# A change to a kernel

A Trainium2 kernel in Tile. Each change is traced through the code before it is run; then its result is given, and at the end why.

## The inputs

From the reference program:

~~~python
D_MODEL = 1024
BATCH = 1
SEQ = 512
DEPTH = 2
RW_HEADS = 8
RW_HEAD_DIM = 64
RW_WIDTH = RW_HEADS * RW_HEAD_DIM
RW_DECAY_RANK = 64
RW_ICLR_RANK = 64
RW_GATE_RANK = 128
RW_COLS = 3 * RW_WIDTH + RW_DECAY_RANK + RW_ICLR_RANK + RW_GATE_RANK
RW_GN_EPS = 64e-5
RET_HEADS = 4
RET_QK_DIM = 64
RET_V_DIM = 128
RET_QK_WIDTH = RET_HEADS * RET_QK_DIM
RET_V_WIDTH = RET_HEADS * RET_V_DIM
RET_COLS = 2 * RET_QK_WIDTH + 2 * RET_V_WIDTH
RET_CHUNK = 128
ROPE_BASE = 10000.0
SG_GROUPS = 4
SG_CHUNK = 128
SG_WIDTH = 512
SG_GROUP_DIM = SG_WIDTH // SG_GROUPS
SG_COLS = 2 * SG_WIDTH
N_BRANCH = 3
BRANCH_WIDTH = 512
GATE_COLS = N_BRANCH * D_MODEL
IN_COLS = RW_COLS + RET_COLS + SG_COLS + GATE_COLS
D_FF = 2816
CONV_WIDTH = 3
EPS = 1e-6
kernel_name = "hybrid_rwkv7_retention_sgu_gated_merge"
~~~

The reference program's inputs, by name, type and shape:

~~~text
x: float32 [1, 512, 1024]
norm1_g: float32 [2, 1024]
w_in: float32 [2, 1024, 7424]
rw_mu: float32 [2, 1792]
rw_w0: float32 [2, 512]
rw_w_up: float32 [2, 64, 512]
rw_a0: float32 [2, 512]
rw_a_up: float32 [2, 64, 512]
rw_g_up: float32 [2, 128, 512]
rw_k_k: float32 [2, 512]
rw_k_a: float32 [2, 512]
rw_r_k: float32 [2, 8, 64]
rw_lnx_g: float32 [2, 8, 64]
rw_lnx_b: float32 [2, 8, 64]
sg_ln_g: float32 [2, 512]
sg_ln_b: float32 [2, 512]
sg_w_s: float32 [2, 4, 128, 128]
sg_b: float32 [2, 4, 128]
w_branch: float32 [2, 3, 512, 1024]
w_out: float32 [2, 1024, 1024]
norm2_g: float32 [2, 1024]
ffn_w_up: float32 [2, 1024, 5632]
ffn_conv_w: float32 [2, 3, 5632]
ffn_conv_b: float32 [2, 5632]
ffn_w_down: float32 [2, 2816, 1024]
final_g: float32 [1024]
~~~

## The kernel

This version passes the check below. Parts that the changes do not touch are left out, as marked.

~~~python
import math
from contextlib import ExitStack, nullcontext, suppress
import numpy as np
import concourse.bass as bass
from concourse import mybir
F32 = mybir.dt.float32
F32R = mybir.dt.float32r
AF = mybir.ActivationFunctionType
ALU = mybir.AluOpType
AX = mybir.AxisListType
ADD, SUB, MUL, POW, MAX = ALU.add, ALU.subtract, ALU.mult, ALU.pow, ALU.max
L = 2
D = 1024
S = 512
NC = 4
NFF = 22
DFF = 2816
RWC, RETC, SGC = 1792, 1536, 1024
NU, NR, NFP = 31, 16, 39
FIRST = (12, 4, 0, 8)
FILL = (36, 2, 1)
KEPT = 6
SEQ = "0 H 0 S 0 U S U S 0 S 0 0 S 2 2 Y 0 0 2 1 2 1 2 1 2 1 2 1 2 1 1 1"
NRAW = 3
RING = 4096
AHEAD = {None: 2, "p": 4, "r": 3, "f": 3, "u": 5, "q": 4}
DEEP = 6
EXP_HALF = math.exp(-0.5)
PC = {}
# ... lines 30 to 34 left out
NPC = _o
CC = {}
# ... lines 37 to 40 left out
NCC = _o
class Emit:
    def __init__(self, ctx, tc, a, plan=None):
# ... lines 44 to 47 left out
        tp = lambda n, b, **k: ctx.enter_context(tc.tile_pool(name=n, bufs=b, **k))
        self.pp = tp("pp", 6)
        self.cp = tp("cp", 1)
        self.wp = tp("wp", 2)
# ... lines 52 to 55 left out
        self.ps = tp("ps", 4, space=bass.MemoryType.PSUM)
        self.dp = tp("dp", 1, space=bass.MemoryType.DRAM)
        self.cnt = 0
    def nm(self, s):
        self.cnt += 1
        return f"{s}_{self.cnt}"
    def u(self, shape=(128, 512), dt=F32, n="u"):
        return self.up.tile(list(shape), dt, name=self.nm(n), tag="u")
    def acc(self, shape=(128, 512)):
        return self.pa.tile(list(shape), F32, name=self.nm("acc"), tag="acc")
    def sm(self, shape=(128, 512)):
        return self.ps.tile(list(shape), F32, name=self.nm("sm"), tag="sm")
    def small(self, shape, n="s", bufs=None):
        kw = {} if bufs is None else {"bufs": bufs}
        return self.sp.tile(list(shape), F32, name=self.nm(n), tag=n, **kw)
    def rw(self, shape, n, bufs):
        return self.rwp.tile(list(shape), F32, name=self.nm(n), tag=n, bufs=bufs)
    def r(self, shape=(128, 512), dt=F32, n="r"):
        return self.rg.tile(list(shape), dt, name=self.nm(n), tag="r")
    def unit(self, name, l, i, c0, n=512):
        at = len(self.used)
        self.used.append((name, l, i, c0, n, self.pool))
        if self.plan is None:
            self.load(self.used[at])
            self.part(self.used[at])
            return self.parts.pop()
        assert self.plan[at] == self.used[at]
        done = 0
        while self.npart < len(self.plan):
            u = self.plan[self.npart]
            if u[5] == "p" and done > 1 and self.npart > at:
                break
            done += 1
            if self.npart > at and (self.npart - at > AHEAD[u[5]] or u[5] == "f" and self.fp is None):
                break
            while self.nraw < len(self.plan) and self.nraw < self.npart + (DEEP if self.plan[self.nraw][5] == "q" else NRAW):
                self.load(self.plan[self.nraw])
            self.part(u)
        return self.parts.pop(0)
    def kept(self, i):
        if self.keep:
            self.tc.keep_in_program_order(i)
    def load(self, u):
        name, l, i, c0, n, _ = u
        raw = self.u(n="wr") if u[5] == "q" and self.nraw % 2 else self.wp.tile([128, 512], F32, name=self.nm("wr"), tag="wr", bufs=NRAW)
        src = self.tsum[(l, *i)] if name == "tsum" else self.a[name][l, i]
        with self.tc.high_priority():
            self.kept(self.nc.sync.dma_start(raw[:, :n], src[:, c0:c0 + n]))
        self.raws.append(raw)
        self.nraw += 1
    def part(self, u):
        raw, n, pool = self.raws.pop(0), u[4], u[5]
        self.turn = (self.turn + 1) % 5 if pool in ("p", "q") else 4
        if pool is None or self.turn < 3:
            hi, lo = [self.wp.tile([128, 512], F32R, name=self.nm(t), tag=t, bufs=3) for t in ("wh", "wl")]
        else:
            hi, lo = [{"f": self.f, "r": self.r, "u": self.u, "p": self.u, "q": self.u}[pool](dt=F32R, n=t) for t in ("sh", "sl")]
        with self.tc.high_priority() if pool in (None, "p", "q") else nullcontext():
            self.kept(self.nc.scalar.copy(hi[:, :n], raw[:, :n]))
            self.kept(self.nc.vector.tensor_tensor(lo[:, :n], raw[:, :n], hi[:, :n], op=SUB))
        self.parts.append((hi, lo))
        self.npart += 1
    def split(self, src, al=None):
        al = al or self.u
        hi, lo = al(dt=F32R, n="hi"), al(dt=F32R, n="lo")
        self.nc.scalar.copy(hi, src)
        self.nc.vector.tensor_tensor(lo, src, hi, op=SUB)
        return hi, lo
    def mm3(self, ps, w, x, start, stop, **kw):
        (wh, wl), (xh, xl) = w, x
        def mm(*x, **y):
            i = self.nc.tensor.matmul(*x, **y, **kw)
            if self.pin:
                self.tc.keep_in_program_order(i)
        mm(ps, wh, xl, start=start, stop=False)
        mm(ps, wh, xh, start=False, stop=False)
        mm(ps, wl, xh, start=False, stop=stop)
    def matF(self, ps, w, xs):
        for _ in self.matFg(ps, w, xs):
            pass
    def matFg(self, ps, w, xs):
        K = len(xs)
        for k0 in range(0, K, 4):
            nk = min(4, K - k0)
            hi, lo = self.unit(*w[:3], w[3] + k0 * 128, nk * 128)
            for j in range(nk):
                k = k0 + j
                sl = slice(j * 128, j * 128 + 128)
                self.mm3(ps, (hi[:, sl], lo[:, sl]), xs[k], k == 0, k == K - 1)
            yield
    def colF(self, l, idx):
        ps = self.acc()
        self.matF(ps, ("wall", l, idx, 0), self.h)
        return ps
    def supK(self, l, idx):
        pss = [self.acc() for _ in range(NC)]
        for k in range(8):
            w = self.unit("wall", l, idx + k // 2, k % 2 * 512)
            xh, xl = self.h[k]
            for c in range(NC):
                cs = slice(c * 128, c * 128 + 128)
                self.mm3(pss[c], (xh[:, cs], xl[:, cs]), w, k == 0, k == 7)
            if k < 7:
                yield
        return pss
    def supT(self, l, idx):
        w = [self.unit("wall", l, idx + k // 2, k % 2 * 512) for k in range(8)]
        for c in range(NC):
            ps = self.acc()
            for k in range(8):
                (wh, wl), (xh, xl) = w[k], self.h[k]
                xh, xl = xh[:, c * 128:c * 128 + 128], xl[:, c * 128:c * 128 + 128]
                self.mm3(ps, (xh, xl), (wh, wl), k == 0, k == 7)
            yield c, ps
    def norm_z(self, st, xj, gname):
        g = self.p(gname, len(st["z"]))
        hi, lo = self.u(dt=F32R, n="hi"), self.u(dt=F32R, n="lo")
        self.kept(self.nc.scalar.activation(hi, xj, AF.Copy, scale=g))
        self.kept(self.nc.vector.scalar_tensor_tensor(lo, xj, g, hi, op0=MUL, op1=SUB))
        st["z"].append((hi, lo))
    def norm_sq(self, st, xj):
        sq = self.u(n="sq")
        self.kept(self.nc.scalar.activation(sq, xj, AF.Square))
        if st["acc"] is not None:
            self.kept(self.nc.vector.tensor_tensor(sq, st["acc"], sq, op=ADD))
        st["acc"] = sq
    def turned(self, o, T, t, q):
        self.nc.vector.transpose(T.rearrange("p (f j d) -> p j f d", j=4, d=32), t.rearrange("p (j f d) -> p j f d", j=4, d=32))
        d = self.trip(T, q)
        for f in range(4):
            q.dma_start(o[32 * f:32 * f + 32, :].rearrange("d (a x) -> d a x", a=4), d[:, f * 128:f * 128 + 128].rearrange("(a d) x -> d a x", d=32))
    def trip(self, t, q):
        d = self.dp.tile([128, 512], F32, name=self.nm("tr"))
        q.dma_start(d, t)
        return d
    def sums(self, l):
        P, V, po = self.nc.gpsimd, self.nc.vector, self.tc.keep_in_program_order
        for q in range(NFF // 2):
            b = [self.pp.tile([128, 512], F32, name=self.nm("pre"), tag="pre") for _ in range(4)]
            for i, t in enumerate(b):
                po(P.dma_start(t, self.a["wdt"][l - 1, 2 * q + i // 2][:, i % 2 * 512:i % 2 * 512 + 512]))
            yield
            for p, o, x, op in ((7, 3, 1, SUB), (5, 1, 0, SUB), (6, 0, 3, ADD), (4, 2, 0, SUB)):
                po(V.tensor_tensor(b[o], b[o], b[x], op=op))
                self.tsum[l, q, p] = self.dp.tile([128, 512], F32, name=self.nm("ts"))
                po(P.dma_start(self.tsum[l, q, p], b[o]))
                if p == 5:
                    yield
            yield
    def presum(self, l, ok=True):
        if ok and l == L - 1:
            next(self.sum, None)
    def norm_new(self):
        return {"z": [], "acc": None}
    def norm_stats(self, st):
        nc = self.nc
        pt = self.sm((128, 4))
        for c in range(NC):
            self.tc.keep_in_program_order(nc.tensor.matmul(pt[:, c:c + 1], st["acc"][:, c * 128:c * 128 + 128], self.c("ones")[:, 0:1], start=True, stop=True))
        ms = self.small((128, 4), "ms")
        nc.vector.tensor_scalar(ms, pt, 1.0 / D, 1e-6, op0=MUL, op1=ADD)
        self.rsT = self.small((128, 4), "rs")
        nc.gpsimd.tensor_tensor(self.rsT, ms, self.c("mhalf")[:, 0:4], op=POW)
    def norm_rows(self):
        pb = self.sm()
        for c in range(NC):
            self.tc.keep_in_program_order(self.nc.tensor.transpose(pb[:, c * 128:c * 128 + 128], self.rsT[:, c:c + 1].to_broadcast([128, 128]), self.c("ident")))
        self.rsF = self.small((128, 512), "rsF", bufs=1)
        self.nc.scalar.copy(self.rsF, pb)
    def norm_bcast(self, st, cols):
        nc, po = self.nc, self.tc.keep_in_program_order
# ... lines 227 to 231 left out
        nc.scalar.activation(rms, pb, AF.Sqrt, scale=1.0 / D, bias=self.c("eps"))
        self.rsF = self.small((128, 512), "rsF", bufs=1)
        for c in range(NC):
            cs = slice(c * 128, c * 128 + 128)
            nc.vector.reciprocal(self.rsF[:, cs], rms[:, cs])
        if cols:
            t = self.u((128, 4, 4, 32), n="rst")
            nc.vector.transpose(t.rearrange("p c b r -> p (c b r)"), self.rsF)
            self.rsT = self.small((128, 4), "rs")
            for b in range(4):
                nc.gpsimd.tensor_copy(self.rsT[32 * b:32 * b + 32, :], t[32 * b:32 * b + 32, :, b, 0])
    def firstK(self, st):
        self.h, self.pin = st["z"], True
        pss = [self.acc() for _ in FIRST]
        for k in range(8):
            if k == 6:
                self.norm_stats(st)
            elif k == 7:
                self.norm_rows()
            hi, lo = self.unit("wk0", 0, k, 0)
            for i, ps in enumerate(pss):
                s = slice(i * 128, i * 128 + 128)
                self.mm3(ps, (hi[:, s], lo[:, s]), self.h[k], k == 0, k == 7)
        self.pin = False
        return pss
    def firstF(self, l, ids, st, at):
        self.h = st["z"]
        pss = [self.acc() for _ in ids]
        gs = [self.matFg(ps, ("wall", l, i, 0), self.h) for ps, i in zip(pss, ids)]
        self.pin = True
        for i, g in enumerate(gs + gs):
            if i == at:
                self.norm_bcast(st, l and ids[0] == 12)
            next(g)
        self.pin = False
        return pss
    def c(self, n):
        i = list(CC).index(n)
        end = list(CC.values())[i + 1] if i + 1 < len(CC) else NCC
        return self.con[:, CC[n]:end]
    def p(self, n, j):
        return self.pc[:, PC[n] + j:PC[n] + j + 1]
    def run(self):
        nc, tc, a, V = self.nc, self.tc, self.a, self.nc.vector
        self.con = self.cp.tile([128, NCC], F32, name="con")
        self.tsum = {}
        self.rst = self.cp.tile([128, 512], F32, name="rst")
        self.bonesR = self.cp.tile([128, 128], F32R, name="bonesR")
        self.ones = self.cp.tile([128, 128], F32R, name="ones")
        V.memset(self.rst, 1.0)
        wu = self.acc()
        for i in range(5):
            nc.tensor.matmul(wu[:, 0:256], self.rst[:, 0:128], self.rst[:, 256:512], start=True, stop=True)
        self.pc = self.sp.tile([128, 64], F32, name="g1", tag="g1", bufs=1)
        st = self.norm_new()
        xs = [self.u(n="x") for _ in range(8)]
        self.keep = True
        with tc.high_priority():
            tc.keep_in_program_order(nc.scalar.dma_start(self.pc[:, 0:8], a["pcols"][0][:, PC["n1"]:PC["n1"] + 8]))
            for j in range(8):
                tc.keep_in_program_order((nc.scalar if j in (1, 3) else nc.sync).dma_start(xs[j], a["xT"][:, j, :]))
                if self.plan and j in (0, 1, 2):
                    self.load(self.plan[self.nraw])
        tc.keep_in_program_order(nc.scalar.copy(self.small((128, 1), "ms"), self.rst[:, 0:1]))
        tc.keep_in_program_order(nc.scalar.copy(self.ones, self.rst[:, 0:128]))
        for step in "z0 w z1 w z2 w z3 s0 s1 w z4 s2 z5 s3 w c z6 s4 w z7 s5 s6 s7 w w".split():
            if step == "w":
                if self.plan:
                    if self.nraw == self.npart:
                        self.load(self.plan[self.nraw])
                    self.part(self.plan[self.npart])
            elif step == "c":
                g1 = self.pc
                self.load_pc(0)
                tc.keep_in_program_order(nc.scalar.dma_start(self.con, a["con"]))
                self.pc, g1 = g1, self.pc
            elif step[0] == "z":
                self.norm_z(st, xs[int(step[1])], "n1")
            else:
                self.norm_sq(st, xs[int(step[1])])
        self.keep, self.pc = False, g1
        xd = [a["xT"][:, j, :] for j in range(8)]
        for l in range(L):
            mg = self.mixer(l, st)
            st = self.norm_new()
            x = self.wout(l, mg, xd, st)
            st["sq"] = self.split(st["acc"])
            act = self.ffn_up(l, st, x if l == L - 1 else None)
            if l == L - 1:
                self.last(act)
            else:
                st = self.norm_new()
                x, xd = self.ffn_down(l, act, x, st)
                st["sq"] = self.split(st["acc"])
            self.rp.__exit__(None, None, None)
            self.fp = None
    def load_pc(self, l):
        self.pc = self.sp.tile([128, NPC], F32, name=self.nm("pc"), tag="pc")
        self.tc.keep_in_program_order(self.nc.scalar.dma_start(self.pc, self.a["pcols"][l]))
    def mixer(self, l, nst):
        self.pool = None
        with self.tc.tile_pool(name=f"rw{l}", bufs=1) as rp:
            self.rwp = rp
            self.filler = self.fillers(l)
            st = self.rwkv(l, nst)
        for _ in self.filler:
            pass
        self.rp = self.tc.tile_pool(name=f"ff{l}", bufs=NFP)
        self.fp = self.rp.__enter__()
        self.gup, self.bs, self.ws = self.f(n="gup"), self.f((128, 4, 128), n="bs"), self.f((128, 4, 128), n="ws")
        with self.tc.high_priority():
            self.nc.sync.dma_start(self.gup, self.a["gup"][l])
        self.nc.sync.dma_start(self.bs.rearrange("p g i -> p (g i)"), self.a["sgb"][l:l + 1, :].to_broadcast([128, 512]))
        self.nc.sync.dma_start(self.ws, self.a["sgw"][l])
        self.pool = "f"
        sg, out = self.sgu_v(l), self.rwkv_out(l, *st)
        self.nc.vector.tensor_tensor(self.ws, self.ws, self.c("le").unsqueeze(1).to_broadcast([128, 4, 128]), op=MUL)
        self.qk = []
        for c in range(NC):
            self.qk.append(self.f(n="qkT"))
            self.turned(self.qk[c], self.f(n="qkt"), self.ro[c], self.nc.sync)
        self.wsp = self.split(self.ws.rearrange("p g i -> p (g i)"), self.f)
        for step in (sg, sg, out, sg, None, out, sg, out, out):
            next(step) if step else self.sgu_bias()
        yrw, ysg, mg, out, m2 = self.yrw, [], [], [], 0
        self.pool = "r"
        rest = self.sgu_u(l, range(2, 4))
        rows = iter([(None, 0, (0, 1)), (0, 1), (1, 2, (2,)), (2, 3, (3,)), (3, None)])
        for step in SEQ.split():
            if step == "S":
                ysg += self.ret_row(*next(rows))
            elif step == "H":
                self.ret_heads()
            elif step == "U":
                next(rest), next(rest)
            elif step == "Y":
                yret = self.ret_out()
            elif step == "0":
                mg.append(self.merge(l, 0, len(mg), yrw))
            elif step == "2":
                mg[m2] = self.merge(l, 2, m2, ysg, mg[m2])
                m2 += 1
            else:
                out.append(self.split(self.merge(l, 1, len(out), yret, mg[len(out)], self.nc.vector), self.f))
        return out
    def fillers(self, l):
        yield from self.gates(l)
        yield from self.ret_proj(l)
        self.ug = []
        yield from self.sgu_u(l, range(2))
    def gates(self, l):
        self.gd = {}
        for br in range(3):
            for m in range(8):
                pg = self.acc()
                g = self.matFg(pg, ("wall", l, 34 + br * 8 + m, 0), self.h)
                next(g)
                yield
                next(g)
                t = self.u(n="gth")
                self.nc.vector.tensor_tensor(t, pg, self.rsF, op=MUL)
                self.nc.scalar.activation(t, t, AF.Tanh, scale=0.5)
                d = self.dp.tile([128, 512], F32, name=self.nm("gd"))
                self.nc.scalar.dma_start(d, t)
                self.gd[br, m] = d
                yield
    def fill(self, n, pin=False):
        self.pin = pin
        for _ in range(n):
            next(self.filler, None)
        self.pin = False
    def f(self, shape=(128, 512), dt=F32, n="a"):
        return self.fp.tile(list(shape), dt, name=self.nm(n), tag="a")
    def rwkv(self, l, nst):
        nc, V, A, a = self.nc, self.nc.vector, self.nc.scalar, self.a
        T, P = nc.tensor, nc.gpsimd
        q8 = lambda t: t.rearrange("p (c t) -> p c t", t=64)
# ... lines 409 to 419 left out
        po(V.tensor_scalar(nkk, pcol("kk", 4), -0.5, None, op0=MUL))
        n2, pr, sw = self.small((128, 4, 8), "n2"), self.small((128, 4, 16), "pr"), self.small((128, 4, 8), "sw")
        Ws = []
        for i in range(2):
            wua, s = self.u(n="wua"), self.u(dt=F32R, n="wus")
            self.tc.keep_in_program_order(nc.scalar.dma_start(wua, a["wua"][l, i]))
            A.copy(s, wua)
            Ws.append((wua, s))
        ready = dict(zip(FIRST, self.firstF(l, FIRST[:3], nst, 3) if l else self.firstK(nst)))
        for i, (wua, s) in enumerate(Ws):
            self.tc.keep_in_program_order(P.tensor_tensor(s[64:128, :], wua[64:128, :], s[64:128, :], op=SUB))
            Ws[i] = s
        def col(m):
            ps = ready.pop(m) if m in ready else self.colF(l, m)
            p = self.r(n="rwp")
            V.tensor_tensor(p, ps, self.rsF, op=MUL)
            t = self.r(n="rwc")
            A.activation(t, p, AF.Identity, scale=omu[:, m:m + 1])
            V.scalar_tensor_tensor(t[:, 1:], p[:, :511], self.p("mu", m), t[:, 1:], op0=MUL, op1=ADD)
            return t
        wa = col(12)
        Xs = []
        for i in range(2):
            x = self.u(n="wax")
            for h in range(2):
# ... lines 445 to 447 left out
                else:
                    P.tensor_copy(o, s)
            hi, lo = self.u(dt=F32R, n="hi"), self.u(dt=F32R, n="lo")
            A.copy(hi, x)
            P.tensor_tensor(lo, x, hi, op=SUB)
            Xs.append((hi, lo))
        GB = self.rwp.tile([128, 32, 128], F32, name=self.nm("GB"))
        F = self.rwp.tile([128, 4, 8], F32, name=self.nm("F"))
        xb, U, St = [self.rwp.tile([128, 4, 64], F32, name=self.nm(n)) for n in ("XB", "U", "S")]
# ... lines 457 to 459 left out
        def cols3(m):
            kc.append(col(4 + m))
            rc.append(col(m))
            Vf.append(col(8 + m))
        def prep(m):
            k, r, v = kc[m], rc[m], Vf[m]
            ms = slice(m * 128, m * 128 + 128)
            pL, pA = self.sm(), self.sm()
            for o, w, (xh, xl) in zip((pL, pA), Ws, Xs):
                T.matmul(o, w[:, ms], xl, start=True, stop=False)
                T.matmul(o, w[:, ms], xh, start=False, stop=True)
            x, y = [self.rw((128, 8, 128), n, 4) for n in ("X", "Y")]
            bk = self.rw((128, 8, 2, 64), "bk", 4)
            t1, t2, t3 = [self.rw((128, 2, 512), "cs", 3) for _ in range(3)]
            ld = t1[:, 0, :]
            cx = t1.rearrange("p a t -> p (a t)")[:, 504:1024].rearrange("p (c t) -> p c t", t=65)
# ... lines 476 to 517 left out
        def bonus(m):
            kp, r, v = kc[m], rc[m], Vf[m]
            V.scalar_tensor_tensor(kp, r, self.p("rk", m), kp, op0=MUL, op1=MUL)
            kh, kl = self.split(kp, self.r)
            pbn = self.sm()
            po(T.matmul(pbn, self.bonesR, kl, start=True, stop=False))
            po(T.matmul(pbn, self.bonesR, kh, start=False, stop=True))
            V.tensor_tensor(kp, v, pbn, op=MUL)
            bv.append(kp)
# ... lines 527 to 546 left out
        V.tensor_scalar(gd, gd, 0.5, 0.5, op0=MUL, op1=ADD)
        def turn(o, d, head):
            n = o.shape[1] // 2
            for h in range(2):
                for j in range(2):
                    r = 64 * head(h) + 32 * j
                    nc.sync.dma_start(o[r:r + 32, :].rearrange("d (e x) -> d e x", e=2), d[hv[h], j * n:j * n + n].rearrange("(e d) x -> d e x", d=32))
        def vturn(m):
            t, o = self.r(n="vT"), self.r(n="Vt")
            V.transpose(t.rearrange("p (j c d) -> p c j d", j=2, d=32), Vf[m].rearrange("p (c j d) -> p c j d", j=2, d=32))
            turn(o, self.trip(t, nc.sync), lambda h: 1 - h)
            Vf[m] = o
        def bturn(m, g):
            t, o = self.r(n="bkT"), self.r(n="bkS")
            V.transpose(t.rearrange("p (q c d) -> p c q d", c=4, d=32), BK[m][:, 4 * g:4 * g + 4].rearrange("p c a (e d) -> p c (a e) d", d=32))
            d = self.trip(t, nc.sync)
            for a in range(2):
                turn(o[:, 256 * a:256 * a + 256], d[:, 256 * a:256 * a + 256], lambda h: h ^ a)
            back.append((BK[m][:, 4 * g:4 * g + 4].rearrange("p c a (e d) -> p a c e d", d=32), o.rearrange("p (a e c d) -> p a c e d", a=2, e=2, d=32)))
# ... lines 566 to 573 left out
        n2 = n2.rearrange("p m c -> p (m c)")
# ... lines 575 to 577 left out
        def turns():
            for m in range(4):
                bturn(m, 0)
        self.solve(GB, n2, turns)
        yT, mh = [], [(m, h) for m in range(4) for h in range(2)]
        def mm(o, l, r, start=False):
            po(T.matmul(o, l, r, start=start, stop=True, skip_group_check=True))
# ... lines 585 to 588 left out
        Q = self.sm((128, 2, 4, 64))
        for m, h in mh:
            mm(Q[hv[h], 1, m, :], Y[m][hv[1 - h], 0, 0:64], vop(hv[1 - h], m, 0), m == 0)
        for c in range(8):
# ... lines 593 to 607 left out
            Q = self.sm((128, 2, 4, 64)) if c < 7 else None
# ... lines 609 to 656 left out
        nc, V, A, T, a = self.nc, self.nc.vector, self.nc.scalar, self.nc.tensor, self.a
# ... lines 658 to 671 left out
    def solve(self, G, n2, then):
        V, A, T = self.nc.vector, self.nc.scalar, self.nc.tensor
# ... lines 674 to 676 left out
        def diag(d):
            for i, R in enumerate(grp):
                g = G[R, :, 32 * (i % 2):32 * (i % 2) + 32]
                o, s = (d[R], g) if d is GD else (g, d[R])
                if i < 2:
                    A.copy(o, s)
                else:
                    self.nc.gpsimd.tensor_copy(o, s)
        GD = self.rw((128, 32, 32), "cs", 3)
# ... lines 686 to 688 left out
        NS = self.rw((128, 32, 32), "cs", 3)
        TS = self.rw((128, 32, 32), "cs", 3)
        TMP = self.rwp.tile([128, 288], F32, name=self.nm("TMP"))
# ... lines 692 to 696 left out
        V.tensor_tensor(NS, NS, nu.unsqueeze(1).to_broadcast([128, 32, 32]), op=MUL)
# ... lines 698 to 703 left out
        V.tensor_tensor(TS, TS, nu.unsqueeze(2).to_broadcast([128, 32, 32]), op=MUL)
        TD = self.rw((128, 32, 32), "cs", 3)
        for e in (slice(0, 16), slice(16, 32)):
            V.transpose(TD[:, :, e].rearrange("p u s -> p s u"), TS[:, :, e].rearrange("p t s -> p s t"))
        TT = self.rw((128, 32, 32), "cs", 3)
# ... lines 709 to 733 left out
    def ret_proj(self, l):
        nc, V, A, a = self.nc, self.nc.vector, self.nc.scalar, self.a
# ... lines 736 to 745 left out
        self.ro, self.vt, self.yg, self.R, self.Rc, self.sc = [], [], [], None, None, None
        qs = [self.u(n="qs") for _ in pss]
        for c, ps in enumerate(pss):
            A.activation(qs[c], ps, AF.Identity, scale=self.rsT[:, c:c + 1])
        yield
        rot, pss = self.rotate(l, qs, tabs), []
        del qs
        for i, out in ((18, self.vt), (22, self.yg)):
            g = self.supK(l, i)
            while True:
                try:
                    next(g)
                except StopIteration as e:
                    pss = e.value
                    break
                next(rot, None)
                yield
            for c, ps in enumerate(pss):
                t = self.u(n="vt")
                A.activation(t, ps, AF.Identity, scale=self.rsT[:, c:c + 1])
# ... lines 766 to 769 left out
                out.append(t)
            yield
    def tabs(self, l, c):
        t = [self.u((128, 2, 256), n="tab") for _ in range(2)]
        for i in range(2):
            self.nc.gpsimd.dma_start(t[i], self.a["rot"][:, i, c:c + 2, :])
        return t
    def rotate(self, l, qs, tabs):
        nc, V, a, po = self.nc, self.nc.vector, self.a, self.tc.keep_in_program_order
        for c in range(NC):
            s = qs.pop(0)
            tab = tabs[c // 2]
            src = s.rearrange("p (h e d) -> p h e d", e=2, d=32)
            Cc, Ss = [t[:, c % 2, :].rearrange("p (h d) -> p h d", d=32) for t in tab]
            o = self.u(n="ro")
            ov = o.rearrange("p (h e d) -> p h e d", e=2, d=32)
            b = self.u((128, 8, 2, 32), n="rb_")
            po(V.tensor_tensor(ov, src, Cc.unsqueeze(2).to_broadcast([128, 8, 2, 32]), op=MUL))
            po(V.tensor_tensor(b[:, :, 0, :], src[:, :, 1, :], Ss, op=MUL))
            yield
            po(V.tensor_tensor(b[:, :, 1, :], src[:, :, 0, :], Ss, op=MUL))
            po(V.tensor_tensor(ov[:, :, 0, :], ov[:, :, 0, :], b[:, :, 0, :], op=SUB))
            po(V.tensor_tensor(ov[:, :, 1, :], ov[:, :, 1, :], b[:, :, 1, :], op=ADD))
            self.ro.append(o)
            yield
    def ret_heads(self):
        A, V = self.nc.scalar, self.nc.vector
        self.qF, self.kF = [], []
        for c in range(NC):
            t = self.r((128, 4, 4, 32), n="qF")
            A.copy(t, self.qk[c].rearrange("p (a j d) -> p j a d", j=4, d=32))
            t = t.rearrange("p j a d -> p j (a d)")
            self.qF.append(t[:, 0:2])
            self.kF.append(t[:, 2:4])
        del self.qk
        self.kd = []
        for c in range(NC - 1):
            kd = self.r((128, 4, 64), n="kd")
            V.tensor_tensor(kd, self.ro[c][:, 256:512].rearrange("p (h d) -> p h d", d=64),
                            self.c("kdec").unsqueeze(2).to_broadcast([128, 4, 64]), op=MUL)
            self.kd.append(kd)
    def ret_row(self, read, score, gates=()):
        nc, V, A, T, po = self.nc, self.nc.vector, self.nc.scalar, self.nc.tensor, self.tc.keep_in_program_order
        hv = [slice(0, 64), slice(64, 128)]
        out = [self.sgu_out(g) for g in gates]
        R, X, hd = self.R, [self.sm((128, 4, 128)) for _ in range(2)], [(j, h) for j in range(2) for h in range(2)]
        new = [True, True]
        def mm(h, i, lhsT, rhs, stop=True):
            po(T.matmul(X[h][:, i, :], lhsT, rhs, start=new[h], stop=stop, skip_group_check=True))
            new[h] = False
        if read is not None:
            v, g = self.vt[read], self.yg[read]
            for j, h in hd:
                i = 2 * j + h
                mm(h, j, self.sc[:, j, h, :], v[:, 128 * i:128 * i + 128], read == 0)
            for j, h in hd if read else ():
                mm(h, j, self.qF[read][hv[h], j, :], self.Rc[hv[h], j, :])
        if score is not None:
            for j, h in hd:
                mm(h, 2 + j, self.kF[score][hv[h], j, :], self.qF[score][hv[h], j, :])
        if read is not None:
            y = self.u((128, 2, 2, 128), n="ry")
            for h in range(2):
                A.copy(y[:, :, h, :], X[h][:, 0:2, :])
        if score is not None:
            sc = self.u((128, 2, 2, 128), n="sc")
            rm = self.c("rmask").rearrange("p (j h i) -> p j h i", h=2, i=128)
            for h in range(2):
                V.tensor_tensor(sc[:, :, h, :], X[h][:, 2:4, :], rm[:, :, h, :], op=MUL)
            self.sc, self.Rc = sc, R
            if score < NC - 1:
                kd, v = self.kd.pop(0), self.vt[score]
                pk = self.sm((128, 2, 128))
# ... lines 843 to 847 left out
                    if score == 0:
                        V.tensor_copy(Rn[:, j, :], pk[:, j, :])
                    else:
                        V.scalar_tensor_tensor(Rn[:, j, :], R[:, j, :], self.c("rdec")[:, j:j + 1], pk[:, j, :], op0=MUL, op1=ADD)
                self.R = Rn
        if read is not None:
            y = y.rearrange("p j h e -> p (j h) e")
            sq = self.u((128, 4, 128), n="rsq")
            A.activation(sq, y, AF.Square)
            ss = self.small((128, 4), "rss")
            V.tensor_reduce(ss, sq, axis=AX.X, op=ADD)
            V.tensor_scalar(ss, ss, 4.0 / 128, 4e-6, op0=MUL, op1=ADD)
            rr = self.small((128, 4), "rrr")
            nc.gpsimd.tensor_tensor(rr, ss, self.c("mhalf")[:, 0:4], op=POW)
            for i in range(4):
                o = g[:, 128 * i:128 * i + 128]
                V.scalar_tensor_tensor(o, y[:, i, :], rr[:, i:i + 1], o, op0=MUL, op1=MUL)
        return out
    def ret_out(self):
        out = []
        for h in range(4):
            pt = self.sm()
            for c in range(NC):
                self.tc.keep_in_program_order(self.nc.tensor.transpose(pt[:, c * 128:c * 128 + 128], self.yg[c][:, h * 128:h * 128 + 128], self.c("ident")))
            out.append(self.split(pt, self.f))
        return out
    def sgu_v(self, l):
        nc, V, A, a = self.nc, self.nc.vector, self.nc.scalar, self.a
        self.vg = []
        for c, ps in self.supT(l, 30):
            v = self.r(n="sgv")
            A.activation(v, ps, AF.Gelu, scale=self.rsT[:, c:c + 1])
            st = self.small((128, 6), "bst")
            V.bn_stats(st, v)
            mv = self.small((128, 2), "bmv")
            V.bn_aggr(mv, st)
            ve = self.small((128, 1), "bve")
            V.tensor_scalar(ve, mv[:, 1:2], 1e-6, None, op0=ADD)
            rs = self.small((128, 1), "brs")
            nc.gpsimd.tensor_tensor(rs, ve, self.c("mhalf")[:, 0:1], op=POW)
            V.tensor_scalar(v, v, mv[:, 0:1], rs[:, 0:1], op0=SUB, op1=MUL)
            self.vg.append(v)
            yield
    def sgu_u(self, l, gs):
        for g in gs:
            pu = self.acc()
            f = self.matFg(pu, ("wall", l, 26 + g, 0), self.h)
            next(f)
            yield
            next(f)
            ug = self.u(n="sgu")
            self.nc.vector.tensor_tensor(ug, pu, self.rsF, op=MUL)
            self.nc.scalar.activation(ug, ug, AF.Gelu)
            self.ug.append(ug)
            yield
    def sgu_bias(self):
        nc, V = self.nc, self.nc.vector
        bs = self.bs
        pb = self.sm((128, 4, 128))
        for i in (1, 0):
            nc.tensor.matmul(pb, self.ones, self.wsp[i], start=i == 1, stop=i == 0)
        for g in range(4):
            V.scalar_tensor_tensor(bs[:, g, :], pb[:, g, :], self.p("sb", g), bs[:, g, :], op0=MUL, op1=ADD)
    def sgu_out(self, g):
        V, T = self.nc.vector, self.nc.tensor
        pm = self.sm((128, 4, 128))
        for c in range(NC):
            self.tc.keep_in_program_order(T.matmul(pm[:, c, :], self.vg[c][:, g * 128:g * 128 + 128], self.ws[:, g, :], start=True, stop=True))
        t = self.u((128, 4, 128), n="sgm")
        V.scalar_tensor_tensor(t, pm, self.p("sg", g), self.bs[:, g, :].unsqueeze(1).to_broadcast([128, 4, 128]), op0=MUL, op1=ADD)
        t2 = t.rearrange("p c i -> p (c i)")
        V.tensor_tensor(t2, t2, self.ug[g], op=MUL)
        return self.split(t2, self.f)
    def merge(self, l, br, m, y, sum=None, add=None):
        nc = self.nc
        t = self.f(n="gth")
        nc.gpsimd.dma_start(t, self.gd[br, m])
        ps = self.acc()
        self.matF(ps, ("wall", l, 58 + br * 4 + m // 2, m % 2 * 512), y)
        nc.vector.scalar_tensor_tensor(t, t, 1.0, ps, op0=ADD, op1=MUL)
        if sum is None:
            return t
        (add or nc.gpsimd).tensor_tensor(sum, sum, t, op=ADD)
        return sum
    def wout(self, l, mg, xd, st):
        nc, V = self.nc, self.nc.vector
        out = []
        for m in range(8):
            xi = self.u(n="xi")
            nc.sync.dma_start(xi, xd[m])
            ps = self.acc()
            self.matF(ps, ("wall", l, 70 + m, 0), mg)
            V.scalar_tensor_tensor(xi, ps, 0.5, xi, op0=MUL, op1=ADD)
            out.append(xi)
            self.norm_z(st, xi, "n2")
            self.norm_sq(st, xi)
        return out
    def ffn_up(self, l, st, x):
        nc, V, A = self.nc, self.nc.vector, self.nc.scalar
        nt = [0]
        self.xt = []
        def at(**kw):
            nt[0] += 1
            return (self.f if nt[0] <= NFP else self.r)(dt=F32R, n="ah")
        act, pair = [], []
        first = self.firstF(l, (78, 79, 80), st, 3)
        self.sum = self.sums(l)
        self.presum(l)
        for i in range(NFF):
            if x and i % 2 == 1 and i < 17:
                o = self.r(n="xt")
                self.turned(o, self.r(n="xT"), x[i // 2], nc.gpsimd)
                self.xt.append(o.rearrange("p (a c d) -> p c a d", c=4, d=32))
            cs = []
            self.keep = l == L - 1 and i > 1
            for j in (i, NFF + i):
                ps = first.pop(0) if first else self.colF(l, 78 + 2 * i + (j >= NFF))
                if pair:
                    act.append(self.halves(*pair, i // 2 - 1, at))
                    pair = []
                u = self.u(n="fu")
                V.tensor_tensor(u, ps, self.rsF, op=MUL)
                t = self.u(n="cv")
                A.activation(t, u, AF.Identity, scale=self.p("cw2", j), bias=self.p("cb", j))
                V.scalar_tensor_tensor(t[:, 1:], u[:, :511], self.p("cw1", j), t[:, 1:], op0=MUL, op1=ADD)
                V.scalar_tensor_tensor(t[:, 2:], u[:, :510], self.p("cw0", j), t[:, 2:], op0=MUL, op1=ADD)
                cs.append(t)
                self.presum(l, i < NFF - 2 and (i % 2 or j > i))
            g, v = cs
            th = self.u(n="fth")
            A.activation(th, g, AF.Silu)
            V.scalar_tensor_tensor(th, th, 2.0, v, op0=MUL, op1=MUL)
            if l < L - 1:
                act.append(self.split(th, at))
            elif i % 2 == 0:
                even = th
            else:
                pair = [even, th]
        self.keep = False
        if pair:
            act.append(self.halves(*pair, NFF // 2 - 1, at))
        return act
    def halves(self, a, b, q, at):
        V, P, h = self.nc.vector, self.nc.gpsimd, [slice(0, 256), slice(256, 512)]
        s, d = [self.wp.tile([128, 512], F32, name=self.nm(t), tag=t, bufs=3) for t in ("wh", "wl")]
        ab = self.dp.tile([128, 512], F32, name=self.nm("ab"))
        if q % 2 == 0:
            self.s4 = self.dp.tile([128, 512], F32, name=self.nm("s4"))
        P.dma_start(ab[:, h[0]], a[:, h[0]])
        P.dma_start(ab[:, h[1]], b[:, h[0]])
        V.tensor_tensor(s[:, h[0]], a[:, h[1]], b[:, h[1]], op=ADD)
        V.tensor_tensor(s[:, h[1]], s[:, h[0]], a[:, h[0]], op=SUB)
        V.tensor_tensor(d[:, h[0]], b[:, h[0]], s[:, h[1]], op=SUB)
        P.dma_start(self.s4[:, h[q % 2]], d[:, h[0]])
        V.tensor_tensor(d[:, h[1]], a[:, h[0]], a[:, h[1]], op=SUB)
        t = hi, lo = at(), at()
        for o, x in ((h[0], d[:, h[1]]), (h[1], b[:, h[1]])):
            self.nc.scalar.copy(hi[:, o], x)
            V.tensor_tensor(lo[:, o], x, hi[:, o], op=SUB)
        return self.split(s, at), t, ab, self.s4
    def ffn_down(self, l, act, x, st):
        nc, V = self.nc, self.nc.vector
        self.load_pc(l + 1)
        xd = []
        for m in range(8):
            ps = self.acc()
            self.matF(ps, ("wdn", l, m, 0), act)
            V.scalar_tensor_tensor(x[m], ps, 0.5, x[m], op0=MUL, op1=ADD)
            self.norm_z(st, x[m], "n1")
            self.norm_sq(st, x[m])
            d = self.dp.tile([128, 512], F32, name=self.nm("xd"))
            nc.gpsimd.dma_start(d, x[m])
            xd.append(d)
        return x, xd
    def last(self, act):
        nc, V, A, P, po = self.nc, self.nc.vector, self.nc.scalar, self.nc.gpsimd, self.tc.keep_in_program_order
        Q, H = NFF // 2, [slice(0, 512), slice(512, 1024)]
        fg = [self.u(n="fg") for _ in range(2)]
        ss, bias = self.small((128, NC), "fss", 1), self.small((128, NC), "fbi", 1)
        self.pin = True
        def unit(p, q):
            if p > 3:
                return self.unit("tsum", L - 1, (q, p), 0)
            return self.unit("wdt", 0, 2 * q + (p > 1), 512 * (p == 3))
        def prod(ps, x, at, r, w, first, end, **kw):
            cs = slice(at + 128 * r, at + 128 * r + 128)
            self.mm3(ps, (x[0][:, cs], x[1][:, cs]), w, first, end, **kw)
        def fetch(src, n):
            o = self.u(n="sp")
            po(nc.sync.dma_start(o[:, :n], src[:, :n]))
            return o, n
        def both(o, n):
            hi, lo = self.f(dt=F32R, n="hi"), self.f(dt=F32R, n="lo")
            po(A.copy(hi[:, :n], o[:, :n]))
            po(V.tensor_tensor(lo[:, :n], o[:, :n], hi[:, :n], op=SUB))
            return hi, lo
        def side(i):
            if i % 4 == 1 and i // 4 < Q:
                raws.append(fetch(act[i // 4][2], 512))
            if i % 8 == 3 and i // 8 < 5:
                raws.append(fetch(act[i // 4 + 1][3], 512))
            if i == 42:
                raws.append(fetch(act[Q - 1][3], 256))
            if i >= 8 and i % 4 == 0:
                ab.append(both(*raws.pop(0)))
            if i >= 10 and i % 8 == 2 and len(s4) < 5:
                s4.append(both(*raws.pop(0)))
        def half(ps):
            t = self.u(n="e")
            po(A.activation(t, ps, AF.Copy, scale=0.5))
            return t
        def addx(ps, h, c):
            y = self.r(n="v")
            for j in range(4):
                v = lambda t: t[:, 128 * j:128 * j + 128].rearrange("p (a d) -> p a d", d=32)
                x = self.xt[4 * h + j][:, c]
                V.scalar_tensor_tensor(v(y), v(ps), 0.5, x, op0=MUL, op1=ADD)
            return y
        def plus(y, ps, z):
            return V.scalar_tensor_tensor(y, ps, 0.5, z, op0=MUL, op1=ADD)
        def square(y, s):
            return A.activation(self.u(n="sq")[:, 0:y.shape[1]], y, AF.Square, accum_out=s)
        def factor(s, b):
            rs = self.small((128, 1), "frs", 4)
            po(A.activation(rs, s, AF.Sqrt, scale=1.0 / D, bias=b))
            po(V.reciprocal(rs, rs))
            return rs
        pss = {p: [(self.acc if p in (7, 5) else self.sm)() for _ in range(2)] for p in (7, 5, 6, 4)}
        self.pool, ab, s4, e1, f0, raws, n = "q", [], [], [], [], [], 0
        for q in range(Q):
            self.keep = q > 1
            s, t = act[q][:2]
            for p in (7, 5, 6, 4) if q < Q - 1 else (6, 7, 5, 4):
                w = unit(p, q)
                side(n)
                n += 1
                x, at = {7: (t, 0), 5: (s, 0), 6: (s, 256), 4: (t, 256)}[p]
                for r in range(2):
                    prod(pss[p][r], x, at, r, w, q == 0, q == Q - 1)
                if q == Q - 1 and p in (6, 7):
                    for r in range(2):
                        (e1 if p == 6 else f0).append(half(pss[p][r]))
            if 0 < q < 3:
                self.presum(L - 1)
            if q == 1:
                for h in range(2):
                    nc.gpsimd.dma_start(fg[h], self.a["fgr"][:, H[h]].to_broadcast([128, 512]))
        out = {1: pss[6], 2: [self.acc() for _ in range(2)], 3: [self.acc() for _ in range(2)]}
        def go(p, q, r, w):
            x, at = {1: lambda: (ab[q], 0), 2: lambda: (ab[q], 256), 3: lambda: (s4[q // 2], q % 2 * 256)}[p]()
            prod(out[p][r], x, at, r, w, q == 0 and p > 1, q == Q - 1, skip_group_check=p == 1)
        v = {}
        for q in range(Q):
            w = unit(1, q)
            if q == 0:
                ab.append(both(*raws.pop(0)))
# ... lines 1104 to 1109 left out
            if q < 2:
                v[2, q], v[3, q] = addx(pss[5][q], 1, 2 + q), addx(pss[5][q], 1, q)
            elif q < 4:
                v[1, q - 2] = addx(pss[4][q - 2], 0, q)
            elif q < 6:
                y, r = e1[q - 4], q - 4
# ... lines 1116 to 1190 left out
_INV_FREQ = [float.fromhex(s) for s in (
# ... lines 1192 to 1218 left out
    cs = np.stack([np.cos(ang.astype(np.float64)), np.sin(ang.astype(np.float64))], 0)
# ... lines 1220 to 1224 left out
def _chunks(w):
    K, N = w.shape
    return w.reshape(K // 128, 128, N // 128, 128).transpose(2, 1, 0, 3).reshape(N // 128, 128, K)
def _tblock(w):
    return w.reshape(4, 2, 128, 512).transpose(0, 2, 1, 3).reshape(4, 128, 1024)
def _cols(v):
    return v.reshape(-1, 128).T
def _layout(i):
    wall, pcols = [], []
# ... lines 1234 to 1252 left out
        pcols.append(np.concatenate([_cols(c[n]) for n in PC], 1))
# ... lines 1254 to 1266 left out
def kernel(**inputs):
# ... lines 1268 to 1272 left out
    for last in (False, True):
        nc = _bacc.Bacc("TRN2", target_bir_lowering=False, num_devices=1, dynamic_dma_scratch_size=RING)
        args = {n: nc.dram_tensor(n, v.shape, F32, kind="ExternalInput").ap() for n, v in arrays.items()}
        args["out"] = nc.dram_tensor("out", (NC, 128, D), F32, kind="ExternalOutput").ap()
# ... lines 1277 to 1286 left out
~~~

## The check

Each version is built for the chip and then run in the instruction-level simulator with its race detector on. The run must end, and the outputs must be finite and agree with the reference within bounds. A version can fail by a data race, a semaphore race, a deadlock, NaN or inf, wrong values, a read of memory that it has not written, or a refusal by the build. The simulator fills memory that was never written with NaN and refuses most reads of bytes that still belong to an earlier tile. Tile gives a tile its slot at its first write; tiles of one tag take their slots in the order in which the code first writes them, while other ready work may be reordered; a deadlock over slots is found when the kernel is built.

## Change 1, to the kernel above

~~~diff
--- before.py
+++ after.py
@@ -159,14 +159,19 @@
                 yield
         return pss
     def supT(self, l, idx):
-        w = [self.unit("wall", l, idx + k // 2, k % 2 * 512) for k in range(8)]
-        for c in range(NC):
-            ps = self.acc()
+        w = []
+        for cs in ((0, 1), (2, 3)):
+            pss = [self.acc() for _ in cs]
             for k in range(8):
-                (wh, wl), (xh, xl) = w[k], self.h[k]
-                xh, xl = xh[:, c * 128:c * 128 + 128], xl[:, c * 128:c * 128 + 128]
-                self.mm3(ps, (xh, xl), (wh, wl), k == 0, k == 7)
-            yield c, ps
+                if len(w) == k:
+                    w.append(self.unit("wall", l, idx + k // 2, k % 2 * 512))
+                xh, xl = self.h[k]
+                for ps, c in zip(pss, cs):
+                    self.mm3(ps, (xh[:, c * 128:c * 128 + 128], xl[:, c * 128:c * 128 + 128]), w[k], k == 0, k == 7)
+                if cs[0] and k in (2, 5):
+                    yield None, None
+            for c in cs:
+                yield c, pss[c % 2]
     def norm_z(self, st, xj, gname):
         g = self.p(gname, len(st["z"]))
         hi, lo = self.u(dt=F32R, n="hi"), self.u(dt=F32R, n="lo")
@@ -316,7 +321,7 @@
             st = self.norm_new()
             x = self.wout(l, mg, xd, st)
             st["sq"] = self.split(st["acc"])
-            act = self.ffn_up(l, st, x if l == L - 1 else None)
+            act = self.ffn_up(l, st, x)
             if l == L - 1:
                 self.last(act)
             else:
@@ -349,9 +354,9 @@
         self.qk = []
         for c in range(NC):
             self.qk.append(self.f(n="qkT"))
-            self.turned(self.qk[c], self.f(n="qkt"), self.ro[c], self.nc.sync)
+            self.turned(self.qk[c], self.f(n="qkt"), self.ro[c], self.nc.gpsimd)
         self.wsp = self.split(self.ws.rearrange("p g i -> p (g i)"), self.f)
-        for step in (sg, sg, out, sg, None, out, sg, out, out):
+        for step in (sg, sg, out, sg, out, sg, None, out, sg, out, sg):
             next(step) if step else self.sgu_bias()
         yrw, ysg, mg, out, m2 = self.yrw, [], [], [], 0
         self.pool = "r"
@@ -875,6 +880,9 @@
         nc, V, A, a = self.nc, self.nc.vector, self.nc.scalar, self.a
         self.vg = []
         for c, ps in self.supT(l, 30):
+            if ps is None:
+                yield
+                continue
             v = self.r(n="sgv")
             A.activation(v, ps, AF.Gelu, scale=self.rsT[:, c:c + 1])
             st = self.small((128, 6), "bst")
@@ -948,13 +956,15 @@
         self.xt = []
         def at(**kw):
             nt[0] += 1
-            return (self.f if nt[0] <= NFP else self.r)(dt=F32R, n="ah")
+            own = (self.u if 8 < nt[0] <= 24 else self.f) if l == L - 1 else self.f
+            return (own if nt[0] < 4 * (NFF // 2) else self.r)(dt=F32R, n="ah")
         act, pair = [], []
         first = self.firstF(l, (78, 79, 80), st, 3)
         self.sum = self.sums(l)
         self.presum(l)
+        zn = []
         for i in range(NFF):
-            if x and i % 2 == 1 and i < 17:
+            if l == L - 1 and i % 2 == 1 and i < 17:
                 o = self.r(n="xt")
                 self.turned(o, self.r(n="xT"), x[i // 2], nc.gpsimd)
                 self.xt.append(o.rearrange("p (a c d) -> p c a d", c=4, d=32))
@@ -965,8 +975,15 @@
                 if pair:
                     act.append(self.halves(*pair, i // 2 - 1, at))
                     pair = []
-                u = self.u(n="fu")
-                V.tensor_tensor(u, ps, self.rsF, op=MUL)
+                if l < L - 1 or 2 * i + (j > i) < 10:
+                    u = self.u(n="fu")
+                    V.tensor_tensor(u, ps, self.rsF, op=MUL)
+                    if l == L - 1 and not first:
+                        zn.append(self.renorm(x[len(zn)], len(zn)))
+                        if len(zn) == 8:
+                            self.h = zn
+                else:
+                    u = ps
                 t = self.u(n="cv")
                 A.activation(t, u, AF.Identity, scale=self.p("cw2", j), bias=self.p("cb", j))
                 V.scalar_tensor_tensor(t[:, 1:], u[:, :511], self.p("cw1", j), t[:, 1:], op0=MUL, op1=ADD)
@@ -987,6 +1004,10 @@
         if pair:
             act.append(self.halves(*pair, NFF // 2 - 1, at))
         return act
+    def renorm(self, x, k):
+        t = self.r(n="zt")
+        self.nc.vector.scalar_tensor_tensor(t, x, self.p("n2", k), self.rsF, op0=MUL, op1=MUL)
+        return self.split(t, self.f)
     def halves(self, a, b, q, at):
         V, P, h = self.nc.vector, self.nc.gpsimd, [slice(0, 256), slice(256, 512)]
         s, d = [self.wp.tile([128, 512], F32, name=self.nm(t), tag=t, bufs=3) for t in ("wh", "wl")]
~~~

### Trace

1. Hunks, in the diff's order.
 - `supT`: chunks go in pairs (0,1) and (2,3), with two `acc` tiles per pair; weight units are fetched inside the first pair; two `yield None, None` are added.
 - `run`: `ffn_up` gets `x` in both layers.
 - `mixer`: the qk `turned` DMAs move from `nc.sync` to `nc.gpsimd`; the step tuple grows from 9 to 11.
 - `sgu_v`: skips `ps is None`.
 - `ffn_up`, `at`: chooses among pools `u`, `f`, `r` by a new count and by layer.
 - `ffn_up`, the `xt` test becomes `l == L - 1`.
 - `ffn_up`, loop: the rsF multiply is dropped after the first ten column blocks of layer 1, and `renorm` rebuilds `self.h`.
 - `renorm`: new; one `r` tile and two `f` tiles per call.

2. `supT` by hand. For `cs=(0,1)`, k=0..7: `len(w) == k` holds each time, so units 0..7 are fetched once each, in the old order and all before the first yield. The recorded plan therefore keeps its order and `assert self.plan[at] == self.used[at]` holds. For `cs=(2,3)`, `len(w)` is 8, so nothing is fetched; `cs[0]` is 2, so it yields None at k=2 and k=5. `pss[c % 2]` gives 0,1,0,1. Start and stop are at k==0 and k==7, on separate accumulator tiles. The interleaving of two groups touches two tiles and so two banks, as PSUM is padded to a bank per tile. Values are unchanged.

3. Do the generator steps still come out even? `sgu_v` now yields c0, c1, None, None, c2, c3: six. The tuple has `sg` at positions 0,1,3,5,8,10: six. `out` stands at 2,4,7,9: four, as in the old tuple. `None` runs `sgu_bias` after `self.wsp` is assigned. All four `vg` tiles are appended before `sgu_out` reads them. Closed.

4. Does `turned` on GpSimd stay legal? Two kinds of plain fp32 DMA, SBUF to DRAM and DRAM to SBUF, with no cast and no transpose flag; partitions step in dim 0 on the SBUF side (`o[32 * f:32 * f + 32, :]`, with `a` and `x` within the row). The Trainium skill's DMA page restricts only the hardware DMA transpose to the SP/ACT queues; this one transposes on VectorE. The round trip through `d` is ordered by Tile's tracking. Closed.

5. Are the two held `acc` tiles a trouble across the `out` steps? The `acc` pool's size and `rwkv_out` are left out. `supK` holds four `acc` tiles at once, so at least two remain beside the pair. Nothing more can be said here.

6. Now `at`. New lines: `own = (self.u if 8 < nt[0] <= 24 else self.f) if l == L - 1 else self.f` and `return (own if nt[0] < 4 * (NFF // 2) else self.r)(...)`. `NFF // 2` is 11, so the bound is 44. The old bound was `nt[0] <= NFP`, with NFP = 39.

7. Layer 0 (`l < L - 1`): `own` is `self.f`. The loop runs `act.append(self.split(th, at))` for i=0..21, and `split` calls `al` twice. First trips: i=0 takes nt 1,2, both f; i=1 takes 3,4. Middle: i=11 takes 23,24. i=19 takes 39,40, both f; i=20 takes 41,42, f; i=21 takes 43 (f) and 44 (r). So 43 tiles go to tag "a" of the pool. The u exemption does not apply in this layer.

8. How many slots does that pool have? `self.rp = self.tc.tile_pool(name=f"ff{l}", bufs=NFP)` and `self.f` uses `tag="a"` with no own bufs: 39. The constants line `NU, NR, NFP = 31, 16, 39` is not in the diff. The old rule put exactly 39 in f and five in r, which agrees with the size.

9. Can one of the first 39 be released before the 40th is written? The mixer's f tiles (weights, `yrw`, merge outputs) end by `wout`, so at best all 39 are free for activations. An activation tile's last readers are in `ffn_down`: `self.matF(ps, ("wdn", l, m, 0), act)` for m=0..7. Act[0] is read in every m, last in m=7. Its release depends on all of these readers.

10. Could m=7's read of act[0] run while tile 40 (the low half of act[19]) waits? Each m needs its own `acc` tile, and m=0's accumulation needs act[19]'s low half as `xl` before its `stop`. All eight m groups would have to be open at once to read act[0] early; that takes eight `acc` banks beside the `ps` pool's four, of eight in all. So m=7 waits for the `acc` release of an earlier m, which waits for act[19], which waits for a slot freed only after m=7. This is a closed cycle. `at` gives no other way out: 40, 41, 42 and 43 are all f, and no f tile in `ffn_up` of layer 0 is short-lived, since `renorm` and `halves` run only in layer 1 and the running weight units use pool "r".

11. Is the order in which slots are given able to help? Tiles of one tag are first written in code order, so tile 40 cannot be passed over, and any order still needs 43 live tiles at once in 39 slots.

12. Remaining places, briefly. Layer 1: f takes nt 1..8 and 25..43, that is 27, plus 16 from eight `renorm` calls: 43 as well, but the sixteen z tiles are last read by the final `colF`, so late activation tiles can follow them. `zn` grows after `first` is empty: with three ready tiles, the calls run at blocks 2..9, eight of them; `self.h = zn` is set at block 9, and the next `colF` at block 10 is the first to skip the multiply. Consistent. `u = ps` then reads PSUM from ScalarE and VectorE, one PSUM tensor input per VectorE instruction, legal.

13. Weighing: steps 7 to 10 show a demand of 43 simultaneously live tiles on 39 slots in layer 0, certain on every schedule and found while the kernel is built, before any value is computed. No other fault was followed to a failure. The forecast is a slot deadlock in layer 0's `ffn_up`.

Verdict before the run: it deadlocks (chance of passing: 4 in 100).

### Result

The version deadlocked.

~~~text
DeadlockException: Deadlock detected!
Tile ah_1526_7283 (needed by I-7285, InstTensorTensor from kernel.py::122) is waiting for a slot of tag 'a' of pool 'ff0' (bufs=39); all of that tag's slots are held by ah_1133_5552, ah_1134_5553, ah_1147_5608, ah_1148_5609, ah_1168_5701, ah_1169_5702, ah_1189_5794, ah_1190_5795, ah_1210_5887, ah_1211_5888, ah_1231_5980, ah_1232_5981, ah_1252_6073, ah_1253_6074, ah_1273_6166, ah_1274_6167, ah_1294_6259, ah_1295_6260, ah_1315_6352, ah_1316_6353, ah_1336_6445, ah_1337_6446, ah_1357_6538, ah_1358_6539, ah_1378_6631, ah_1379_6632, ah_1399_6724, ah_1400_6725, ah_1420_6817, ah_1421_6818, ah_1441_691 [cut]
Tile wr_1574_7493 (needed by I-7494, InstDMACopy from kernel.py::103) is waiting for a slot of tag 'wr' of pool 'wp' (bufs=3); all of that tag's slots are held by wr_1558_7423, wr_1561_7441, wr_1571_7475.
If the tiles on a line above must be live at the same time, raise bufs= for their tag or give some of them another tag.
  line 1298, in kernel: with suppress(_Noted), _tile.TileContext(nc, schedule_with_timeline_sim=True) as tc, ExitStack() as ctx:
~~~

## Trying a fix

Steps 6 to 10 found it: the bound 44 sends 43 tiles of layer 0 to tag 'a' of 'ff0', with bufs=39. The message's waiting tile ah_1526_7283 is the fortieth, a low half written in split. Its held list is cut; the wr line follows from the stall.

~~~diff
--- before.py
+++ after.py
@@ -958,5 +958,5 @@
             nt[0] += 1
             own = (self.u if 8 < nt[0] <= 24 else self.f) if l == L - 1 else self.f
-            return (own if nt[0] < 4 * (NFF // 2) else self.r)(dt=F32R, n="ah")
+            return (own if nt[0] <= NFP else self.r)(dt=F32R, n="ah")
         act, pair = [], []
         first = self.firstF(l, (78, 79, 80), st, 3)
~~~

Layer 0 now puts 39 activation tiles in tag 'a' and five in 'r', as the passing kernel did. In layer 1, tag 'a' takes 23 activation tiles and 16 from renorm, exactly 39, and 'r' again takes five beside the eight xt tiles. No space is added. The main risk is layer 1, whose 16 activation tiles in 'u', early renorm tiles and slower PSUM release the build has not yet been shown to pass. Chance of passing: 77 in 100.

The patched version passed the check.

The run confirms that the restored bound clears layer 0's deadlock, and that layer 1 passes with `renorm` and the tiles in `u`; it was not run on a chip. The patch cures the fault. It gives up the part of the change that kept activation tiles 40 to 43 out of tag 'r'. The remaining hunks passed together; none was run alone. That the wr line follows from the stall is likely, but no run tested it separately.

## Why change 1 failed

A tile waits until a slot of its tag is released, so tiles that must be live together may not outnumber that tag's `bufs`. The rule comes from the message. Before the change, `nt[0] <= NFP` protected these lines: the bound was the pool's own `bufs=NFP`, so in layer 0 the activation tiles sent to tag 'a' could not outnumber its slots.

On a chip. The build stops while the instructions are being ordered, so no program exists and nothing reaches a chip.

The trace in hindsight. The verdict before the run was right. Steps 7 to 10 decided it and hold: step 7's "i=19 takes 39,40" matches the tile that the message shows waiting.

Step 5 rested on the left-out pool size and `rwkv_out`. The patched version keeps the same `supT` and passes, so the held pair causes no failure in the check.

Step 12's "late activation tiles can follow them" was not shown for layer 1. Under the bound of 44, 8 + 15 activation tiles and 16 from `renorm` already make 39 before tile 40, which the code creates before the last three column blocks are computed. Whether that order would have built was never tested: layer 0 stopped the build, and the patched version stays at 39 in `ffn_up` of layer 1.

To carry over. When a change moves the threshold that sends tiles to one tag, count, per layer, the tiles that stay live until a later phase and compare with that tag's `bufs`.
